# A change to a kernel

A Trainium2 kernel in Tile. Each change is traced through the code before it is run; then its result is given, and at the end why.

## The reference

~~~python
import numpy as np
def setup_inputs():
    batch, heads, seq, dim = 8, 12, 512, 64
    depth = int(np.log2(seq))
    return {
        "Q": np.random.randn(batch, heads, seq, dim).astype(np.float32),
        "K": np.random.randn(batch, heads, seq, dim).astype(np.float32),
        "V": np.random.randn(batch, heads, seq, dim).astype(np.float32),
    }
def reference(Q: np.ndarray, K: np.ndarray, V: np.ndarray) -> np.ndarray:
    batch, heads, seq, dim = Q.shape
    scale = 1.0 / np.sqrt(dim)
    mask = np.zeros((seq, seq))
    for i in range(seq):
        mask[i, i] = 1
        parent = i
        while parent > 0:
            parent = (parent - 1) // 2
            mask[i, parent] = 1
    scores = np.einsum('bhqd,bhkd->bhqk', Q, K) * scale
    scores = scores + (1 - mask) * (-1e9)
    weights = np.exp(scores - np.max(scores, axis=-1, keepdims=True))
    weights = weights / (np.sum(weights, axis=-1, keepdims=True) + 1e-10)
    return np.einsum('bhqk,bhkd->bhqd', weights, V).astype(np.float32)
import numpy as _np_drawn
_drawn = setup_inputs
def setup_inputs():
    _np_drawn.random.seed(105976188)
    return _drawn()
~~~

## The kernel

This version passes the check below.

~~~python
from contextlib import ExitStack
import numpy as np
import ml_dtypes
import concourse.bass as bass
import concourse.tile as tile
from concourse import bass_utils, mybir
from concourse._compat import with_exitstack
CODE = 2048.0
CODE_ROWS = 40
NOUT = 22
BEHIND = 48
UNITS = (
    ("A", 0), ("B", 0), ("L", 3), ("L", 1), ("A", 3), ("B", 3),
    ("T", 0), ("T", 3), ("T", 2), ("T", 1),
    ("A", 2), ("B", 2), ("L", 0), ("L", 2), ("A", 1), ("B", 1),
)
ROWS = {"T": 0, "L": 32, "A": 64, "B": 96}
TOP = 6
TILE2 = (0, 12, 10, 2)
SELF = (2, 3, 2, 3)
ORDER = (2, 0, 3, 1)
PLACE = (1, 3, 0, 2)
def _psum_unit(u):
    return 9 * (u % 2) + u // 2
def _slot_layout(t):
    found = sorted((_psum_unit(u), ROWS[kind]) for u, (kind, s) in enumerate(UNITS) if s == t)
    return [r for _, r in found], [u for u, _ in found]
def _nodes(u0):
    return np.concatenate(
        [4 * (ROWS[kind] + np.arange(32)) + t for kind, t in UNITS[u0:u0 + 4]]
    )
def _path(n):
    return [1.0 if c == "1" else -1.0 for c in bin(n + 1)[3:]]
def _mask_codes():
    k1 = np.zeros((64, 128), np.float32)
    q1 = np.zeros((64, 4, 128), np.float32)
    k2 = np.zeros((64, 128), np.float32)
    q2 = np.zeros((64, 4, 128), np.float32)
    def key(codes, row, bits, col, node):
        path = _path(node)
        assert len(path) <= bits
        codes[row:row + len(path), col] = np.array(path) * CODE
        codes[row + bits, col] = -len(path) * CODE
    def query(codes, row, bits, col, node):
        path = _path(node)[:bits]
        codes[(slice(row, row + len(path)),) + col] = path
        codes[(row + bits,) + col] = 1.0
    for c, node in enumerate(_nodes(TOP)):
        key(k1, 0, 7, c, node)
    for t in range(4):
        for c, node in enumerate(_nodes(TILE2[t])):
            key(k2, 10 * t, 9, c, node)
        for p in range(128):
            node = 4 * p + t
            query(q1, 0, 7, (PLACE[t], p), node)
            if p >= 32:
                query(q2, 10 * (SELF[t] if p < 64 else t), 9, (PLACE[t], p), node)
    return np.concatenate([k1, q1.reshape(64, -1), k2, q2.reshape(64, -1)], axis=1)
EYE = ((0, 1, 2), (2, 3, 2), (6, -2, -1), (0, 3, 2), (1, 2, 1))
def _eye_twice():
    return np.concatenate([np.eye(128, dtype=np.float32)] * 2, axis=1)
@with_exitstack
def kernel_body(
    ctx: ExitStack,
    tc: tile.TileContext,
    Q: bass.AP,
    K: bass.AP,
    V: bass.AP,
    out: bass.AP,
):
    nc = tc.nc
    B, H, S, D = Q.shape
    P = nc.NUM_PARTITIONS
    assert S == 512 and D == 64 and P == 128 and (B * H) % 4 == 0
    scale = float(1.0 / np.sqrt(D))
    NH = B * H
    NQ = NH // 4
    NP = 2 * NQ
    KB, VB = 8, 16
    assert NH % VB == 0
    fp32 = mybir.dt.float32
    bf16 = mybir.dt.bfloat16
    AF = mybir.ActivationFunctionType
    ALU = mybir.AluOpType
    Qr = Q.rearrange("b h (p t) d -> p (b h) (t d)", t=4)
    Kr = K.rearrange("b h (p t) d -> p (b h) (t d)", t=4)
    Vr = V.rearrange("b h (p t) d -> p (b h) (t d)", t=4)
    Or = out.rearrange("b h (p t) d -> p (b h) (t d)", t=4)
    perm_dram = nc.inline_tensor(_eye_twice().astype(ml_dtypes.bfloat16), name="tree_eye")
    code_dram = nc.inline_tensor(
        _mask_codes()[0:CODE_ROWS].astype(ml_dtypes.bfloat16), name="tree_codes"
    )
    ctx.enter_context(tc.manual_schedule())
    consts = ctx.enter_context(tc.tile_pool(name="consts", bufs=1))
    loads = ctx.enter_context(tc.tile_pool(name="loads", bufs=4))
    vloads = ctx.enter_context(tc.tile_pool(name="vloads", bufs=3))
    work = ctx.enter_context(tc.tile_pool(name="work", bufs=4))
    etpool = ctx.enter_context(tc.tile_pool(name="etpool", bufs=3))
    small = ctx.enter_context(tc.tile_pool(name="small", bufs=4))
    opool = ctx.enter_context(tc.tile_pool(name="opool", bufs=NOUT))
    psS = ctx.enter_context(tc.tile_pool(name="psS", bufs=1, space=bass.MemoryType.PSUM))
    psT = ctx.enter_context(tc.tile_pool(name="psT", bufs=1, space=bass.MemoryType.PSUM))
    psO = ctx.enter_context(tc.tile_pool(name="psO", bufs=1, space=bass.MemoryType.PSUM))
    ptile = consts.tile([P, 256], bf16)
    codes = consts.tile([P, 1280], bf16)
    first = {}
    for name, src in (("K", Kr), ("Q", Qr)):
        first[name] = consts.tile([P, 2, 4, D], fp32, name=f"first{name}")
    def first_load(eng, name, src):
        eng.dma_start(
            out=first[name][:, :, :, :].rearrange("p h t d -> p h (t d)"), in_=src[:, 0:2, :]
        )
    first_load(nc.sync, "K", Kr)
    nc.scalar.dma_start(out=ptile[:, :], in_=perm_dram.ap())
    first_load(nc.scalar, "Q", Qr)
    nc.sync.dma_start(out=codes[0:CODE_ROWS, :], in_=code_dram.ap())
    eye = ptile[:, 0:256]
    def eye_blocks(first, x, y):
        return bass.AP(
            eye.tensor, eye.offset + 32 * first,
            [list(eye.ap[0]), [32 * x, 2], [32 * y, 2], [1, 32]],
        )
    qperm, *perms = [eye_blocks(*e) for e in EYE]
    k1code = codes[:, 0:128]
    q1code = codes[:, 128:640]
    k2code = codes[:, 640:768]
    q2code = codes[:, 768:1280]
    idle = consts.tile([P, 512], bf16)
    nc.vector.memset(idle[:, :], 0.0)
    warm = small.tile([P, 1], fp32, name="warm")
    nc.vector.memset(warm[:, :], 0.0)
    nc.scalar.activation(out=warm[:, :], in_=warm[:, :], func=AF.Exp, scale=scale)
    nc.scalar.copy(out=codes[64:64 + CODE_ROWS, :], in_=codes[0:CODE_ROWS, :])
    NV = 2
    NE = 3
    vts, e2s = [], []
    for n in range(NE):
        e2_n = consts.tile([P, 2, 4, 128], bf16, name=f"e2_{n}")
        nc.vector.memset(e2_n[:, :, :, 0:32], 0.0)
        e2s.append(e2_n)
    for n in range(NV):
        vt_n = consts.tile([P, VB, 5, D + 2], bf16, name=f"vt{n}")
        nc.vector.memset(vt_n[:, :, :, D:D + 1], 1.0)
        vts.append(vt_n)
    qsts, ksts, vsts = {}, {}, {}
    issued = {(name, h) for name in ("kst", "qst") for h in (0, 1)}
    qTs, kTs, kqps, obs, ets, ofs = {}, {}, {}, {}, {}, {}
    def load(kept, pool, name, size, src, h0, n):
        b = h0 // size
        issued.update((name, h) for h in range(h0, h0 + n))
        if b not in kept:
            kept[b] = pool.tile([P, size, 4, D], bf16, name=name)
        return nc.gpsimd.dma_start(
            out=kept[b][:, h0 % size:h0 % size + n, :, :].rearrange("p h t d -> p h (t d)"),
            in_=src[:, h0:h0 + n, :],
        )
    def load_k(h0, n):
        return load(ksts, loads, "kst", KB, Kr, h0, n)
    def load_q(h0, n):
        return load(qsts, loads, "qst", KB, Qr, h0, n)
    def load_v(h0, n):
        return load(vsts, vloads, "vst", VB, Vr, h0, n)
    def spread(copy, o, part, h0, h1):
        vt, vst = vts[o % NV], vsts[o]
        assert all(("vst", VB * o + h) in issued for h in range(h0, h1))
        if part < 4:
            first, slot, step = ((2, 0, 3), (2, 2, -1), (1, 3, -3), (1, 1, 1))[part]
            src = vst[32:64, h0:h1, slot, :]
            src = bass.AP(
                src.tensor, src.offset, [list(src.ap[0]), list(src.ap[1]), [step * D, 2], [1, D]]
            )
            dst = vt[32 * part:32 * part + 32, h0:h1, first:first + 3:2, 0:D]
        elif part < 6:
            r = part - 4
            src = vst[64:128, h0:h1, r:3 + r:2, :]
            dst = vt[64 * r:64 * r + 64, h0:h1, 1 + r:4 + r:2, 0:D]
        else:
            j = part - 6
            src = vst[0:32, h0:h1, UNITS[TOP + j][1], :]
            dst = vt[32 * j:32 * j + 32, h0:h1, 0, 0:D]
        return copy(out=dst, in_=src)
    def spread_top(o, h0=0, h1=VB):
        for part in range(6, 10):
            spread(nc.gpsimd.tensor_copy, o, part, h0, h1)
    def transpose_one(dst, i, a, t, units, st, perm):
        step = units[1] - units[0]
        if units[2] - units[1] == step:
            dst = dst[64 * a:64 * a + 64, units[0]:units[3] + 1:step, :]
        else:
            gap = units[2] - units[0]
            dst = dst[64 * a:64 * a + 64, units[0]:units[0] + 2 * gap, :].rearrange(
                "p (x y) c -> p x y c", x=2
            )[:, :, 0:2, :]
        nc.tensor.transpose(
            out=dst, in_=st[2 * i // KB][:, 2 * i % KB + a, t, :], identity=perm
        )
    def transpose(i, halves=(0, 1)):
        if 0 in halves:
            kqps[i] = psT.tile([P, 2, 32, 32], bf16, name="kqp")
        kqp = kqps[i]
        assert all((n, 2 * i + a) in issued for n in ("kst", "qst") for a in range(2))
        for t in range(4 if 0 in halves else 0):
            for a in range(2):
                transpose_one(kqp[:, 0, :, :], i, a, t, _slot_layout(t)[1], ksts, perms[t])
        for x, t in enumerate(ORDER if 1 in halves else ()):
            for a in range(2):
                transpose_one(
                    kqp[:, 1, :, :], i, a, t, [2 * x, 2 * x + 1, 2 * x + 9, 2 * x + 10],
                    qsts, qperm,
                )
    def evac(i):
        kq = work.tile([P, 2, 16, 32], bf16, name="kq")
        kTs[i] = kq[:, 0, :, :]
        qTs[i] = kq[:, 1, :, :].rearrange("p (t u) c -> p t (u c)", t=4)
        src = kqps[i][:, :, 0:18, :]
        src = bass.AP(
            src.tensor, src.offset,
            [list(src.ap[0]), [1024, 2], [32, 8], [9 * 32, 2], [1, 32]],
        )
        nc.vector.tensor_copy(
            out=kq[:, :, :, :].rearrange("p k (x y) c -> p k x y c", y=2), in_=src
        )
    def keys(i, a, u):
        return kTs[i][64 * a:64 * a + 64, u:u + 4, :].rearrange("p u c -> p (u c)")
    def scores1(i):
        sp = psS.tile([P, 2, 512], fp32, name="s1")
        for a in range(2):
            nc.tensor.matmul(
                out=sp[:, a, :], lhsT=k1code[64 * a:64 * a + CODE_ROWS, :],
                rhs=q1code[64 * a:64 * a + CODE_ROWS, :], start=True, stop=False,
            )
        for a in range(2):
            nc.tensor.matmul(
                out=sp[:, a, :], lhsT=keys(i, a, TOP),
                rhs=qTs[i][64 * a:64 * a + 64, :, :].rearrange("p t c -> p (t c)"),
                start=False, stop=True,
            )
        et = etpool.tile([P, 2, 4, 128], bf16, name="e1")
        nc.scalar.activation(
            out=et[:, :, :, :].rearrange("p a t c -> p (a t c)"),
            in_=sp[:, :, :].rearrange("p a c -> p (a c)"),
            func=AF.Exp, scale=scale,
        )
        ets[i] = et
    def scores2(i):
        sp = psS.tile([P, 2, 4, 128], fp32, name="s2")
        flat = sp[:, :, :, :].rearrange("p a t c -> p a (t c)")
        for a in range(2):
            nc.tensor.matmul(
                out=flat[:, a, 32:512], lhsT=k2code[64 * a:64 * a + CODE_ROWS, :],
                rhs=q2code[64 * a:64 * a + CODE_ROWS, 32:512], start=True, stop=False,
            )
        for t, lo, hi in ((2, 32, 192), (0, 192, 256), (3, 288, 448), (1, 448, 512)):
            for a in range(2):
                nc.tensor.matmul(
                    out=flat[:, a, lo:hi], lhsT=keys(i, a, TILE2[t]),
                    rhs=qTs[i][64 * a:64 * a + 64, :, :].rearrange("p t c -> p (t c)")[:, lo:hi],
                    start=False, stop=t == 1,
                )
        nc.scalar.activation(
            out=e2s[i % NE][:, :, :, 32:128].rearrange("p a t c -> p (a t) c"),
            in_=sp[:, :, :, 32:128].rearrange("p a t c -> p (a t) c"),
            func=AF.Exp, scale=scale,
        )
    def values(i):
        if i < NP - 1:
            obs[i] = ob = psO.tile([P, 2, 512], fp32, name="ob")
        else:
            obs[i] = ob = psS.tile([P, 2, 512], fp32, name="s1")
        e1, e2, vt = ets[i], e2s[i % NE], vts[(2 * i // VB) % NV]
        def product(e, a, t, tile_v, lo=0, hi=128, **flags):
            nc.tensor.matmul(
                out=ob[lo:hi, a, 65 * t:65 * t + 65],
                lhsT=e[:, a, PLACE[t], lo:hi],
                rhs=vt[:, 2 * i % VB + a, tile_v, 0:D + 1],
                **flags,
            )
        def halves(a):
            for t in (0, 1):
                product(e2, a, t, 1 + SELF[t], 0, 64, start=False, stop=t == 1)
                product(e2, a, t, 1 + t, 64, 128, start=False, stop=t == 1)
        for a in range(2):
            for t in range(4):
                product(e1, a, t, 0, start=t == 0, stop=False)
            for t in (2, 3):
                product(e2, a, t, 1 + t, start=False, stop=False)
            if i == NP - 1:
                halves(a)
        if i < NP - 1:
            for a in range(2):
                halves(a)
    def norm(i):
        q, r = divmod(i, 2)
        if r == 0:
            ofs[q] = opool.tile([P, 4, 4, D], fp32, name="of")
        o4 = obs[i][:, :, 0:260].rearrange("p a (t c) -> p a t c", c=D + 1)
        rec = small.tile([P, 2, 4, 1], fp32, name="rec")
        for a, n in ((0, 2),) if i < NP - 1 else ((0, 1), (1, 1)):
            nc.vector.reciprocal(out=rec[:, a:a + n, :, :], in_=o4[:, a:a + n, :, D:D + 1])
            nc.vector.tensor_tensor(
                out=ofs[q][:, 2 * r + a:2 * r + a + n, :, :],
                in0=o4[:, a:a + n, :, 0:D],
                in1=rec[:, a:a + n, :, :].to_broadcast([P, n, 4, D]),
                op=ALU.mult,
            )
    def store(eng, q, h0=0, n=4):
        return eng.dma_start(
            out=Or[:, 4 * q + h0:4 * q + h0 + n, :],
            in_=ofs[q][:, h0:h0 + n, :, :].rearrange("p h t d -> p h (t d)"),
        )
    def pool_program():
        ops = [
            (load_k, 2, 2), (load_q, 2, 2), (load_v, 0, 8), (load_k, 4, 4),
            (load_q, 4, 2), (load_q, 6, 2), (load_k, 8, 4), (load_k, 12, 2),
            (load_q, 8, 4), (load_v, 8, 8), (load_k, 14, 2), (load_q, 12, 4),
            (load_q, 16, 8), (load_v, 16, 2), (load_k, 16, 4), (load_v, 18, 2),
            (load_v, 20, 4), (load_v, 24, 8), (load_k, 20, 4), (load_q, 24, 8),
            (load_k, 24, 8), (load_v, 32, 4), (load_v, 36, 4), (load_k, 32, 2),
            (load_v, 40, 8), (load_k, 34, 2), (load_k, 36, 4), (load_q, 32, 8),
        ]
        loaded, stored = 48, 0
        for h in range(40, NH, KB):
            ops += [(load_k, h, KB), (load_q, h, KB)]
            while loaded < min(h + 24, NH):
                ops.append((load_v, loaded, KB))
                loaded += KB
            if True and h % VB == KB:
                ops.append((spread_top, h // VB))
            while 4 * stored + 4 + BEHIND <= h + KB:
                ops.append((store, nc.gpsimd, stored))
                stored += 1
        ops += [(store, nc.gpsimd, q) for q in range(stored, NQ - 1)]
        return ops
    def ready(op, i):
        f, args = op[0], op[1:]
        if f in (load_k, load_q):
            return 2 * (i + 3) >= args[0] + args[1] - 4 * KB
        if f is load_v:
            return 2 * i >= args[0] + args[1] - 3 * VB
        if f is spread_top:
            return 2 * i >= VB * (args[0] + 1 - NV)
        return 2 * i >= 4 * (args[1] + 1)
    BY_VECTOR = {
        0: [(0, 0, 0, 8), (0, 7, 0, 8), (0, 2, 0, 8), (0, 6, 0, 8), (0, 9, 0, 4), (0, 3, 0, 8), (0, 8, 4, 8)],
        1: [(0, 4, 4, 8)],
        2: [(0, 1, 4, 8), (0, 4, 8, 16)],
        3: [(0, 5, 8, 16)],
        4: [(0, 7, 8, 16), (0, 3, 8, 16), (0, 0, 8, 16)],
        6: [(1, 1, 0, 8), (1, 7, 0, 8)],
        7: [(1, 5, 0, 16)],
        8: [(1, 6, 0, 16), (1, 9, 0, 8), (1, 0, 0, 8), (1, 9, 8, 16), (1, 8, 0, 8), (1, 3, 0, 8)],
        9: [(1, 1, 8, 12), (1, 3, 8, 16), (1, 8, 8, 16)],
        10: [(1, 1, 12, 16)],
        11: [(1, 0, 8, 16), (1, 4, 8, 16)],
        13: [(2, 2, 0, 16)],
        14: [(2, 3, 0, 16), (2, 1, 0, 8), (2, 0, 0, 16)],
        15: [(2, 4, 0, 16), (2, 5, 0, 16)],
        17: [(2, 1, 12, 16)],
    }
    BY_SCALAR = {
        0: [(0, 8, 0, 4), (0, 1, 0, 4), (0, 4, 0, 4), (0, 5, 0, 8)],
        2: [(0, 9, 4, 8)],
        3: [(0, 1, 8, 12), (0, 9, 8, 16)],
        4: [(0, 8, 8, 16), (0, 2, 8, 16), (0, 6, 8, 12)],
        5: [(0, 6, 12, 16)],
        6: [(0, 1, 12, 16)],
        7: [(1, 4, 0, 8), (1, 2, 0, 8)],
        10: [(1, 2, 8, 16)],
        12: [(1, 7, 8, 16)],
        13: [(2, 1, 8, 12)],
    }
    STEADY_VECTOR = {2: [(0, 0, 16)], 3: [(1, 0, 16)], 4: [(2, 0, 16)], 5: [(3, 0, 16)], 6: [(4, 0, 16)], 7: [(5, 0, 16)]}
    STEADY_SCALAR = {}
    def spread_by(copy, table, steady, i):
        o, j = divmod(i, 8)
        todo = table.get(i, [])
        if 3 <= o + 1 < NH // VB:
            todo = todo + [(o + 1,) + piece for piece in steady.get(j, [])]
        for args in todo:
            spread(copy, *args)
    program = pool_program()
    def pool(i):
        while program and ready(program[0], i):
            op = program.pop(0)
            op[0](*op[1:])
    def spin(name, n):
        pool, shape = (psS, [P, 2, 512]) if name == "s1" else (psO, [P, 2, 512])
        tile = pool.tile(shape, fp32, name=name)
        for _ in range(n):
            nc.tensor.matmul(
                out=tile[:, 0, :], lhsT=idle[:, 0:128], rhs=idle[:, :], start=True, stop=True
            )
    spin("s1", 9)
    for kept, name, src in ((ksts, "kst", "K"), (qsts, "qst", "Q")):
        kept[0] = loads.tile([P, KB, 4, D], bf16, name=name)
        nc.vector.tensor_copy(out=kept[0][:, 0:2, :, :], in_=first[src][:, :, :, :])
    FIRST = ['XKSQ', 'SKXQDVAT', 'SVAKQ', 'STV', 'SKQV', 'STVD', 'SVT', 'SVKQ', 'SVDKQX']
    pool(-1)
    transpose(0)
    evac(0)
    done, valued = 1, False
    for i in range(NP + 1):
        steps = FIRST[i] if i < len(FIRST) else "SVT"
        for step in steps:
            if step == "S" and i < NP:
                scores1(i)
                scores2(i)
            if step == "V" and i >= 1:
                values(i - 1)
                norm(i - 1)
                valued = True
            if step == "T" and done < NP:
                transpose(done)
                evac(done)
                done += 1
            if step == "K":
                transpose(done, (0,))
            if step == "Q":
                transpose(done, (1,))
                evac(done)
                done += 1
            if step == "X":
                spin("s1" if valued else "ob", 2)
            if step == "D":
                spread_by(nc.vector.tensor_copy, BY_VECTOR, STEADY_VECTOR, i)
            if step == "A":
                spread_by(nc.scalar.copy, BY_SCALAR, STEADY_SCALAR, i)
        if "D" not in steps:
            spread_by(nc.vector.tensor_copy, BY_VECTOR, STEADY_VECTOR, i)
        if "A" not in steps:
            spread_by(nc.scalar.copy, BY_SCALAR, STEADY_SCALAR, i)
        pool(i)
        if i == NP - 1:
            store(nc.sync, NQ - 1, 0, 2)
    assert not program
    store(nc.sync, NQ - 1, 2, 1)
    store(nc.scalar, NQ - 1, 3, 1)
_INS = ['Q', 'K', 'V']
_OUTS = [((8, 12, 512, 64), 'float32')]
def kernel(**inputs):
    import numpy as _np
    import concourse.bacc as _bacc
    import concourse.tile as _tile
    from concourse import mybir as _mybir
    from concourse.bass_utils import run_bass_kernel_spmd as _run
    nc = _bacc.Bacc("TRN2", target_bir_lowering=False, num_devices=1)
    arrays, args = {}, []
    for name in _INS:
        a = _np.ascontiguousarray(inputs[name])
        if a.dtype.kind in "iu":
            a = a.astype(_np.int64)
        arrays[f"in_{name}_dram"] = a
        args.append(nc.dram_tensor(f"in_{name}_dram", a.shape, _mybir.dt.from_np(a.dtype), kind="ExternalInput").ap())
    for i, (shape, dtype) in enumerate(_OUTS):
        dt = _mybir.dt.from_np(_np.dtype(dtype))
        args.append(nc.dram_tensor(f"out_{i}_dram", shape, dt, kind="ExternalOutput").ap())
    with _tile.TileContext(nc) as tc:
        kernel_body(tc, *args)
    r = _run(nc, [arrays], core_ids=[0])
    got = tuple(r.results[0][f"out_{i}_dram"] for i in range(len(_OUTS)))
    return got[0]
~~~

## The check

Each version is built for the chip and then run in the instruction-level simulator with its race detector on. The run must end, and the outputs must be finite and agree with the reference within bounds. A version can fail by a data race, a semaphore race, a deadlock, NaN or inf, wrong values, a read of memory that it has not written, or a refusal by the build. The simulator fills memory that was never written with NaN and refuses most reads of bytes that still belong to an earlier tile. Tile gives a tile its slot at its first write; tiles of one tag take their slots in the order in which the code first writes them, while other ready work may be reordered; a deadlock over slots is found when the kernel is built.

## Change 1, to the kernel above

~~~diff
--- before.py
+++ after.py
@@ -7,8 +7,9 @@
 from concourse._compat import with_exitstack
 CODE = 2048.0
 CODE_ROWS = 40
-NOUT = 22
-BEHIND = 48
+NOUT = 11
+BEHIND = 64
+COARSE = range(4, 12)
 UNITS = (
     ("A", 0), ("B", 0), ("L", 3), ("L", 1), ("A", 3), ("B", 3),
     ("T", 0), ("T", 3), ("T", 2), ("T", 1),
@@ -77,6 +78,7 @@
     NQ = NH // 4
     NP = 2 * NQ
     KB, VB = 8, 16
+    GP = KB // 2
     assert NH % VB == 0
     fp32 = mybir.dt.float32
     bf16 = mybir.dt.bfloat16
@@ -85,6 +87,7 @@
     Qr = Q.rearrange("b h (p t) d -> p (b h) (t d)", t=4)
     Kr = K.rearrange("b h (p t) d -> p (b h) (t d)", t=4)
     Vr = V.rearrange("b h (p t) d -> p (b h) (t d)", t=4)
+    Qc = Q.rearrange("b h (p s) d -> (b h p) (s d)", s=16)
     Or = out.rearrange("b h (p t) d -> p (b h) (t d)", t=4)
     perm_dram = nc.inline_tensor(_eye_twice().astype(ml_dtypes.bfloat16), name="tree_eye")
     code_dram = nc.inline_tensor(
@@ -94,7 +97,7 @@
     consts = ctx.enter_context(tc.tile_pool(name="consts", bufs=1))
     loads = ctx.enter_context(tc.tile_pool(name="loads", bufs=4))
     vloads = ctx.enter_context(tc.tile_pool(name="vloads", bufs=3))
-    work = ctx.enter_context(tc.tile_pool(name="work", bufs=4))
+    work = ctx.enter_context(tc.tile_pool(name="work", bufs=2))
     etpool = ctx.enter_context(tc.tile_pool(name="etpool", bufs=3))
     small = ctx.enter_context(tc.tile_pool(name="small", bufs=4))
     opool = ctx.enter_context(tc.tile_pool(name="opool", bufs=NOUT))
@@ -103,6 +106,7 @@
     psO = ctx.enter_context(tc.tile_pool(name="psO", bufs=1, space=bass.MemoryType.PSUM))
     ptile = consts.tile([P, 256], bf16)
     codes = consts.tile([P, 1280], bf16)
+    qcoarse = consts.tile([P, 2, 4, 4, 32], bf16)
     first = {}
     for name, src in (("K", Kr), ("Q", Qr)):
         first[name] = consts.tile([P, 2, 4, D], fp32, name=f"first{name}")
@@ -142,6 +146,13 @@
         vt_n = consts.tile([P, VB, 5, D + 2], bf16, name=f"vt{n}")
         nc.vector.memset(vt_n[:, :, :, D:D + 1], 1.0)
         vts.append(vt_n)
+    def head(i, a):
+        g, x = divmod(i, GP)
+        return KB * g + GP * a + x if g in COARSE else 2 * i + a
+    def code_order(rows):
+        for n, code in enumerate((q1code, q2code)):
+            src = code[rows:rows + CODE_ROWS, :].rearrange("r (t p x) -> r x t p", t=4, x=4)
+            nc.gpsimd.tensor_copy(out=qcoarse[rows:rows + CODE_ROWS, n, :, :, :], in_=src)
     qsts, ksts, vsts = {}, {}, {}
     issued = {(name, h) for name in ("kst", "qst") for h in (0, 1)}
     qTs, kTs, kqps, obs, ets, ofs = {}, {}, {}, {}, {}, {}
@@ -157,7 +168,16 @@
     def load_k(h0, n):
         return load(ksts, loads, "kst", KB, Kr, h0, n)
     def load_q(h0, n):
-        return load(qsts, loads, "qst", KB, Qr, h0, n)
+        if h0 // KB not in COARSE:
+            return load(qsts, loads, "qst", KB, Qr, h0, n)
+        assert n == KB
+        g = h0 // KB
+        issued.update(("qst", h) for h in range(h0, h0 + n))
+        qsts[g] = loads.tile([P, 2, 16, D], bf16, name="qst")
+        return nc.gpsimd.dma_start(
+            out=qsts[g][:, :, :, :].rearrange("p g s d -> p g (s d)"),
+            in_=Qc[32 * h0:32 * (h0 + n), :].rearrange("(g r) c -> r g c", g=2),
+        )
     def load_v(h0, n):
         return load(vsts, vloads, "vst", VB, Vr, h0, n)
     def spread(copy, o, part, h0, h1):
@@ -182,7 +202,7 @@
     def spread_top(o, h0=0, h1=VB):
         for part in range(6, 10):
             spread(nc.gpsimd.tensor_copy, o, part, h0, h1)
-    def transpose_one(dst, i, a, t, units, st, perm):
+    def transpose_one(dst, a, units, src, perm):
         step = units[1] - units[0]
         if units[2] - units[1] == step:
             dst = dst[64 * a:64 * a + 64, units[0]:units[3] + 1:step, :]
@@ -191,77 +211,119 @@
             dst = dst[64 * a:64 * a + 64, units[0]:units[0] + 2 * gap, :].rearrange(
                 "p (x y) c -> p x y c", x=2
             )[:, :, 0:2, :]
-        nc.tensor.transpose(
-            out=dst, in_=st[2 * i // KB][:, 2 * i % KB + a, t, :], identity=perm
-        )
+        nc.tensor.transpose(out=dst, in_=src, identity=perm)
     def transpose(i, halves=(0, 1)):
+        g, x = divmod(i, GP)
+        coarse = g in COARSE
         if 0 in halves:
             kqps[i] = psT.tile([P, 2, 32, 32], bf16, name="kqp")
         kqp = kqps[i]
-        assert all((n, 2 * i + a) in issued for n in ("kst", "qst") for a in range(2))
+        assert all(("kst", head(i, a)) in issued for a in range(2))
+        assert all(("qst", h) in issued for h in (range(KB * g, KB * g + KB) if coarse else (2 * i, 2 * i + 1)))
         for t in range(4 if 0 in halves else 0):
             for a in range(2):
-                transpose_one(kqp[:, 0, :, :], i, a, t, _slot_layout(t)[1], ksts, perms[t])
-        for x, t in enumerate(ORDER if 1 in halves else ()):
+                transpose_one(
+                    kqp[:, 0, :, :], a, _slot_layout(t)[1], ksts[g][:, head(i, a) % KB, t, :], perms[t]
+                )
+        for y, t in enumerate(ORDER if 1 in halves else ()):
             for a in range(2):
-                transpose_one(
-                    kqp[:, 1, :, :], i, a, t, [2 * x, 2 * x + 1, 2 * x + 9, 2 * x + 10],
-                    qsts, qperm,
-                )
+                if coarse:
+                    transpose_one(
+                        kqp[:, 1, :, :], a, [y // 2 + 9 * (y % 2) + 2 * h for h in range(4)],
+                        qsts[g][:, a, 4 * x + t, :], eye[:, 0:128],
+                    )
+                else:
+                    transpose_one(
+                        kqp[:, 1, :, :], a, [2 * y, 2 * y + 1, 2 * y + 9, 2 * y + 10],
+                        qsts[g][:, 2 * i % KB + a, t, :], qperm,
+                    )
+    kqgs = {}
     def evac(i):
-        kq = work.tile([P, 2, 16, 32], bf16, name="kq")
-        kTs[i] = kq[:, 0, :, :]
-        qTs[i] = kq[:, 1, :, :].rearrange("p (t u) c -> p t (u c)", t=4)
+        g, x = divmod(i, GP)
+        if x == 0:
+            kqgs[g] = work.tile([P, GP, 2, 16, 32], bf16, name="kq")
         src = kqps[i][:, :, 0:18, :]
         src = bass.AP(
             src.tensor, src.offset,
             [list(src.ap[0]), [1024, 2], [32, 8], [9 * 32, 2], [1, 32]],
         )
         nc.vector.tensor_copy(
-            out=kq[:, :, :, :].rearrange("p k (x y) c -> p k x y c", y=2), in_=src
+            out=kqgs[g][:, x, :, :, :].rearrange("p k (x y) c -> p k x y c", y=2), in_=src
         )
     def keys(i, a, u):
-        return kTs[i][64 * a:64 * a + 64, u:u + 4, :].rearrange("p u c -> p (u c)")
+        g, x = divmod(i, GP)
+        return kqgs[g][64 * a:64 * a + 64, x, 0, u:u + 4, :].rearrange("p u c -> p (u c)")
+    def columns(g, whole, lo, hi):
+        whole = whole.rearrange("p (x c) -> p x c", x=4)
+        if g in COARSE:
+            return whole[:, :, lo // 4:hi // 4]
+        return whole.rearrange("p x c -> p (x c)")[:, lo:hi]
+    def queries(i, a, lo, hi):
+        g, x = divmod(i, GP)
+        rows = slice(64 * a, 64 * a + 64)
+        if g in COARSE:
+            return kqgs[g][rows, :, 1, 4 * x:4 * x + 4, :].rearrange("p x t c -> p x (t c)")[
+                :, :, lo // 4:hi // 4
+            ]
+        return kqgs[g][rows, x, 1, :, :].rearrange("p u c -> p (u c)")[:, lo:hi]
+    def query_codes(i, a, n, lo, hi):
+        g = i // GP
+        rows = slice(64 * a, 64 * a + CODE_ROWS)
+        if g in COARSE:
+            whole = qcoarse[rows, n, :, :, :].rearrange("p x t c -> p (x t c)")
+        else:
+            whole = (q1code, q2code)[n][rows, :]
+        return columns(g, whole, lo, hi)
     def scores1(i):
+        g = i // GP
         sp = psS.tile([P, 2, 512], fp32, name="s1")
         for a in range(2):
             nc.tensor.matmul(
-                out=sp[:, a, :], lhsT=k1code[64 * a:64 * a + CODE_ROWS, :],
-                rhs=q1code[64 * a:64 * a + CODE_ROWS, :], start=True, stop=False,
+                out=columns(g, sp[:, a, :], 0, 512), lhsT=k1code[64 * a:64 * a + CODE_ROWS, :],
+                rhs=query_codes(i, a, 0, 0, 512), start=True, stop=False,
             )
         for a in range(2):
             nc.tensor.matmul(
-                out=sp[:, a, :], lhsT=keys(i, a, TOP),
-                rhs=qTs[i][64 * a:64 * a + 64, :, :].rearrange("p t c -> p (t c)"),
-                start=False, stop=True,
+                out=columns(g, sp[:, a, :], 0, 512), lhsT=keys(i, a, TOP),
+                rhs=queries(i, a, 0, 512), start=False, stop=True,
             )
         et = etpool.tile([P, 2, 4, 128], bf16, name="e1")
-        nc.scalar.activation(
-            out=et[:, :, :, :].rearrange("p a t c -> p (a t c)"),
-            in_=sp[:, :, :].rearrange("p a c -> p (a c)"),
-            func=AF.Exp, scale=scale,
-        )
+        if g in COARSE:
+            dst = et[:, :, :, :].rearrange("p a t (c x) -> p a (t c) x", x=4)
+            src = sp[:, :, :].rearrange("p a (x c) -> p a c x", x=4)
+        else:
+            dst = et[:, :, :, :].rearrange("p a t c -> p (a t c)")
+            src = sp[:, :, :].rearrange("p a c -> p (a c)")
+        nc.scalar.activation(out=dst, in_=src, func=AF.Exp, scale=scale)
         ets[i] = et
     def scores2(i):
+        g = i // GP
         sp = psS.tile([P, 2, 4, 128], fp32, name="s2")
         flat = sp[:, :, :, :].rearrange("p a t c -> p a (t c)")
         for a in range(2):
             nc.tensor.matmul(
-                out=flat[:, a, 32:512], lhsT=k2code[64 * a:64 * a + CODE_ROWS, :],
-                rhs=q2code[64 * a:64 * a + CODE_ROWS, 32:512], start=True, stop=False,
+                out=columns(g, flat[:, a, :], 32, 512), lhsT=k2code[64 * a:64 * a + CODE_ROWS, :],
+                rhs=query_codes(i, a, 1, 32, 512), start=True, stop=False,
             )
         for t, lo, hi in ((2, 32, 192), (0, 192, 256), (3, 288, 448), (1, 448, 512)):
             for a in range(2):
                 nc.tensor.matmul(
-                    out=flat[:, a, lo:hi], lhsT=keys(i, a, TILE2[t]),
-                    rhs=qTs[i][64 * a:64 * a + 64, :, :].rearrange("p t c -> p (t c)")[:, lo:hi],
-                    start=False, stop=t == 1,
+                    out=columns(g, flat[:, a, :], lo, hi), lhsT=keys(i, a, TILE2[t]),
+                    rhs=queries(i, a, lo, hi), start=False, stop=t == 1,
                 )
-        nc.scalar.activation(
-            out=e2s[i % NE][:, :, :, 32:128].rearrange("p a t c -> p (a t) c"),
-            in_=sp[:, :, :, 32:128].rearrange("p a t c -> p (a t) c"),
-            func=AF.Exp, scale=scale,
-        )
+        dst, src = e2s[i % NE][:, :, :, 32:128], sp[:, :, :, 32:128]
+        if g in COARSE:
+            src = sp[:, :, :, :].rearrange("p a x (t c) -> p a t c x", t=4)[:, :, :, 8:32, :]
+            pieces = [
+                (dst[:, a, :, :].rearrange("p t (c x) -> p t c x", x=4), src[:, a, :, :, :])
+                for a in range(2)
+            ]
+        else:
+            pieces = [
+                (dst.rearrange("p a t c -> p (a t) c"), src.rearrange("p a t c -> p (a t) c"))
+            ]
+        for dst, src in pieces:
+            nc.scalar.activation(out=dst, in_=src, func=AF.Exp, scale=scale)
     def values(i):
         if i < NP - 1:
             obs[i] = ob = psO.tile([P, 2, 512], fp32, name="ob")
@@ -272,7 +334,7 @@
             nc.tensor.matmul(
                 out=ob[lo:hi, a, 65 * t:65 * t + 65],
                 lhsT=e[:, a, PLACE[t], lo:hi],
-                rhs=vt[:, 2 * i % VB + a, tile_v, 0:D + 1],
+                rhs=vt[:, head(i, a) % VB, tile_v, 0:D + 1],
                 **flags,
             )
         def halves(a):
@@ -290,23 +352,37 @@
             for a in range(2):
                 halves(a)
     def norm(i):
-        q, r = divmod(i, 2)
-        if r == 0:
-            ofs[q] = opool.tile([P, 4, 4, D], fp32, name="of")
+        g = i // GP
+        if i % GP == 0:
+            ofs[g] = opool.tile([P, KB, 4, D], fp32, name="of")
         o4 = obs[i][:, :, 0:260].rearrange("p a (t c) -> p a t c", c=D + 1)
         rec = small.tile([P, 2, 4, 1], fp32, name="rec")
+        first, last = head(i, 0) % KB, head(i, 1) % KB
         for a, n in ((0, 2),) if i < NP - 1 else ((0, 1), (1, 1)):
             nc.vector.reciprocal(out=rec[:, a:a + n, :, :], in_=o4[:, a:a + n, :, D:D + 1])
+            if n == 2:
+                dst = ofs[g][:, first:last + 1:last - first, :, :]
+            else:
+                dst = ofs[g][:, first + a:first + a + 1, :, :]
             nc.vector.tensor_tensor(
-                out=ofs[q][:, 2 * r + a:2 * r + a + n, :, :],
+                out=dst,
                 in0=o4[:, a:a + n, :, 0:D],
                 in1=rec[:, a:a + n, :, :].to_broadcast([P, n, 4, D]),
                 op=ALU.mult,
             )
     def store(eng, q, h0=0, n=4):
+        h = 4 * q + h0
         return eng.dma_start(
-            out=Or[:, 4 * q + h0:4 * q + h0 + n, :],
-            in_=ofs[q][:, h0:h0 + n, :, :].rearrange("p h t d -> p h (t d)"),
+            out=Or[:, h:h + n, :],
+            in_=ofs[h // KB][:, h % KB:h % KB + n, :, :].rearrange("p h t d -> p h (t d)"),
+        )
+    def store_pair(eng, i, a=0, n=2):
+        h0, h1 = head(i, 0), head(i, 1)
+        heads = slice(h0, h1 + 1, h1 - h0) if n == 2 else slice(head(i, a), head(i, a) + 1)
+        rows = slice(heads.start % KB, heads.start % KB + heads.stop - heads.start, heads.step)
+        return eng.dma_start(
+            out=Or[:, heads, :],
+            in_=ofs[h0 // KB][:, rows, :, :].rearrange("p h t d -> p h (t d)"),
         )
     def pool_program():
         ops = [
@@ -315,8 +391,8 @@
             (load_q, 8, 4), (load_v, 8, 8), (load_k, 14, 2), (load_q, 12, 4),
             (load_q, 16, 8), (load_v, 16, 2), (load_k, 16, 4), (load_v, 18, 2),
             (load_v, 20, 4), (load_v, 24, 8), (load_k, 20, 4), (load_q, 24, 8),
-            (load_k, 24, 8), (load_v, 32, 4), (load_v, 36, 4), (load_k, 32, 2),
-            (load_v, 40, 8), (load_k, 34, 2), (load_k, 36, 4), (load_q, 32, 8),
+            (load_k, 24, 8), (load_v, 32, 8), (load_k, 32, 4), (code_order, 0),
+            (load_k, 36, 4), (load_q, 32, 8), (code_order, 64), (load_v, 40, 8),
         ]
         loaded, stored = 48, 0
         for h in range(40, NH, KB):
@@ -324,22 +400,27 @@
             while loaded < min(h + 24, NH):
                 ops.append((load_v, loaded, KB))
                 loaded += KB
-            if True and h % VB == KB:
+            if h % VB == KB:
                 ops.append((spread_top, h // VB))
             while 4 * stored + 4 + BEHIND <= h + KB:
                 ops.append((store, nc.gpsimd, stored))
                 stored += 1
-        ops += [(store, nc.gpsimd, q) for q in range(stored, NQ - 1)]
+        ops += [(store, nc.gpsimd, q) for q in range(stored, NQ - 2)]
+        ops += [(store_pair, nc.gpsimd, i) for i in (NP - 4, NP - 3)]
         return ops
     def ready(op, i):
         f, args = op[0], op[1:]
         if f in (load_k, load_q):
-            return 2 * (i + 3) >= args[0] + args[1] - 4 * KB
+            return 2 * done >= args[0] + args[1] - 4 * KB
+        if f is code_order:
+            return True
         if f is load_v:
             return 2 * i >= args[0] + args[1] - 3 * VB
         if f is spread_top:
             return 2 * i >= VB * (args[0] + 1 - NV)
-        return 2 * i >= 4 * (args[1] + 1)
+        if f is store_pair:
+            return i > args[1]
+        return i >= GP * (args[1] // 2 + 1)
     BY_VECTOR = {
         0: [(0, 0, 0, 8), (0, 7, 0, 8), (0, 2, 0, 8), (0, 6, 0, 8), (0, 9, 0, 4), (0, 3, 0, 8), (0, 8, 4, 8)],
         1: [(0, 4, 4, 8)],
@@ -352,9 +433,10 @@
         9: [(1, 1, 8, 12), (1, 3, 8, 16), (1, 8, 8, 16)],
         10: [(1, 1, 12, 16)],
         11: [(1, 0, 8, 16), (1, 4, 8, 16)],
-        13: [(2, 2, 0, 16)],
-        14: [(2, 3, 0, 16), (2, 1, 0, 8), (2, 0, 0, 16)],
-        15: [(2, 4, 0, 16), (2, 5, 0, 16)],
+        13: [(2, 2, 0, 8)],
+        14: [(2, 3, 0, 16), (2, 1, 0, 8)],
+        15: [(2, 0, 0, 16), (2, 4, 0, 16)],
+        16: [(2, 5, 0, 16), (2, 2, 8, 16)],
         17: [(2, 1, 12, 16)],
     }
     BY_SCALAR = {
@@ -394,13 +476,15 @@
     for kept, name, src in ((ksts, "kst", "K"), (qsts, "qst", "Q")):
         kept[0] = loads.tile([P, KB, 4, D], bf16, name=name)
         nc.vector.tensor_copy(out=kept[0][:, 0:2, :, :], in_=first[src][:, :, :, :])
+    TWICE = (12, 14)
     FIRST = ['XKSQ', 'SKXQDVAT', 'SVAKQ', 'STV', 'SKQV', 'STVD', 'SVT', 'SVKQ', 'SVDKQX']
+    done = 1
     pool(-1)
     transpose(0)
     evac(0)
-    done, valued = 1, False
+    valued = False
     for i in range(NP + 1):
-        steps = FIRST[i] if i < len(FIRST) else "SVT"
+        steps = FIRST[i] if i < len(FIRST) else "SVTT" if i in TWICE else "SVT"
         for step in steps:
             if step == "S" and i < NP:
                 scores1(i)
@@ -431,10 +515,10 @@
             spread_by(nc.scalar.copy, BY_SCALAR, STEADY_SCALAR, i)
         pool(i)
         if i == NP - 1:
-            store(nc.sync, NQ - 1, 0, 2)
+            store_pair(nc.sync, NP - 2)
     assert not program
-    store(nc.sync, NQ - 1, 2, 1)
-    store(nc.scalar, NQ - 1, 3, 1)
+    store_pair(nc.sync, NP - 1, 0, 1)
+    store_pair(nc.scalar, NP - 1, 1, 1)
 _INS = ['Q', 'K', 'V']
 _OUTS = [((8, 12, 512, 64), 'float32')]
 def kernel(**inputs):
~~~

### Trace

1. The diff in order.
- `NOUT` 22→11, `BEHIND` 48→64, `COARSE = range(4, 12)`.
- `GP` = 4; `Qc` is a DRAM view of Q with 16 nodes per row; `work` has 2 buffers; new constant `qcoarse`.
- `head` and `code_order` are new; `load_q` has a coarse branch on tag `qst`.
- `transpose_one`, `transpose` and `evac` now fill `kqgs`, one `kq` tile per four pairs.
- `columns`, `queries`, `query_codes`, `scores1`, `scores2` rewrite matmul and Exp patterns on `s1` and `s2`.
- `values` indexes `vt` by `head(i, a)`.
- `norm`, `store`, `store_pair` use `of` tiles of 8 heads.
- Pool program, `ready`, the spread tables, `TWICE` and the tail stores change.

2. Coarse Q layout. Does the loaded row match the head? `Qc` has 32 rows per head. Group g loads 256 rows as `(g r) c -> r g c`, so partition r, half a, holds head 8g+4a+r//32 and nodes 16p+s. `head` gives `KB * g + GP * a + x`, with x equal to r//32. The DMA is issued by gpsimd; the Trainium skill's DMA page ties a casting DMA to that engine. The tile `[P, 2, 16, D]` is 4096 bytes, like the other `qst` tiles.

3. Coarse transpose. For pair slot x, s=4x+t, so the node is 4(4p+x)+t. The destination units are `y // 2 + 9 * (y % 2) + 2 * h`. For y=3 they are 10, 12, 14, 16: a uniform step of 2. `evac` maps PSUM unit 9·(u%2)+u//2 to u, so u=4h+y. All units lie in 0–7 or 9–16, which is what `evac` reads. Runs are 32 bf16 elements on 4-byte boundaries, which the skill's PSUM page requires for 2-byte transposes.

4. `queries` takes `[rows, :, 1, 4 * x:4 * x + 4, :]`, giving columns (x', place, p) for P=4p+x'. `code_order` rearranges `(t p x) -> r x t p`: the same order. Bounds 32, 192, 256, 288, 448, 512 all divide by 4, and lo=32 becomes 8, which is p≥8, or P≥32. The Exp of `scores2` reads c from 8 to 31 of each place, all written by the code matmul on 8:128. The write goes back to `(c x)`, which is P. These agree.

5. A coarse score reads all four slots of `kqgs[g]`. Are they written by S(16)? `done` after i=0..8 is 2, 4, 5, 6, 7, 8, 9, 10, 11; then 12, 13, 14 after i=9..11; 16 after i=12; 17, 19, 20 after i=13..15. S(16) sees pairs 0..19 done. Later S(i) sees i+4, so S(20) has pairs up to 23. Sufficient.

6. Do two `kq` slots suffice? `evac(20)` is issued in i=16 after S(16), and takes the slot of group 3, last read by S(15). `evac(16)` comes in i=13, after group 2's last read S(11); `evac(8)` comes in i=6, after S(3). No later reader blocks an evac.

7. `qcoarse`: `code_order(0)` follows `load_k(32,4)`, ready at done≥2, so i=0. `load_q(32,8)` and `code_order(64)` need done≥4, so i=1. Both precede S(16). Rows 0–39 and 64–103 are written, and exactly those are read.

8. Pool order. For b=5, `load_k(40)` waits until done≥8, after the readers of b=1. `load_k(32,4)` is queued at i=0, before transposes 2 and 3 of b=0, but what those transposes need (K and Q of heads 4–7) stands ahead of it in the queue. No gate for h is later than i=h/2−12, long before the group's first transpose. Stores s=(h−64)/4 become ready at h/2−28. No cycle appears.

9. Spreads for o=2. Part 1 is 0–8, 8–12, 12–16; part 2 is 0–8, 8–16; parts 0, 3, 4, 5 are whole. The piece of i=17 is heads 12–16, needed first by pair 20. Pairs 16–19 use heads 0–7 of the block, ready after i=16.

10. Space, in bytes per partition: consts 37504, loads 32768, vloads 24576, work 16384, etpool 6144, opool 90112, small about 256; total 207744. About 208 KiB is 212992, so it fits.

11. `norm`. NH=96, so NP=48. For i<47 the destination is `first:last + 1:last - first`. Pair 16 gives rows 0 and 4; pair 46 gives 2 and 6. Right. For i=47 the loop is `((0, 1), (1, 1))` and n is 1, so `dst = ofs[g][:, first + a:first + a + 1, :, :]`. Group 11 is coarse: head(47,0)=91, head(47,1)=95, so first=3, last=7. With a=0 row 3 is written. With a=1 row first+1=4 is written, though the second head's row is 7.

12. Is row 7 of `ofs[11]` written elsewhere? Pair 44 writes 0, 4; pair 45 writes 1, 5; pair 46 writes 2, 6; pair 47 writes 3, 4. Row 7 has no writer. `store_pair(nc.scalar, NP - 1, 1, 1)` has heads 95:96 and rows 7:8, so it reads row 7. `opool` has 11 slots and group 11 is the twelfth tile, so it sits on a freed slot holding an earlier group's output. Those bytes still belong to that earlier tile and the read is refused.

13. Remaining tail. `store(21)` is ready at i=44, after norm(43); `store_pair(44)` and `(45)` at i=45 and 46; 46 at i=47. The stray write to row 4 comes after pair 44's store was issued, and Tile orders that pair. `assert not program` holds.

14. Ranking: layout, slots, space and pool order close. The row-7 read is certain on every schedule and comes at the last store. Were the refusal absent, head 95 would carry another head's result, which is only the secondary reading. The forecast is a read of bytes this tile never wrote.

Verdict before the run: it reads memory that it has not written, or goes out of bounds (chance of passing: 3 in 100).

### Result

The version read memory that it had not written, or went out of bounds.

~~~text
RuntimeError: Attempt to read data for sbuf tensor of_3191 (id: 161) accessed memory that's potentially conflicting with
  - of_293 (line 357, id: 33)
~~~

## Trying a fix

Step 12 found it: `of_3191` is likely `ofs[11]`, and `of_293` likely the old tile in its slot, `ofs[0]`. Step 11's `first + a` must become the row of `head(i, a)`, which `store_pair` already reads; no other printed row index repeats the slip.

~~~diff
--- before.py
+++ after.py
@@ -364,5 +364,6 @@
                 dst = ofs[g][:, first:last + 1:last - first, :, :]
             else:
-                dst = ofs[g][:, first + a:first + a + 1, :, :]
+                row = head(i, a) % KB
+                dst = ofs[g][:, row:row + 1, :, :]
             nc.vector.tensor_tensor(
                 out=dst,
~~~

For pair 47 the two writes now land in rows 3 and 7, the rows that the last two stores read. Pairs 44 to 47 then fill all eight rows of `ofs[11]`, and row 4 keeps head 92. No tile, byte or instruction is added. The remaining risk is wrong values in the coarse layout, hidden until the run ends; the recounted column order, spreads and gates agree. Chance of passing: 93 in 100.

The patched version passed the check.

The pass confirms that writing each head of pair 47 to its own row cures the fault, with no order added and no part of the change given up; the patched version was not run on a chip. The forecast's rows 3 and 7, and head 92 kept in row 4, agree with the code. The check compared all outputs, so the forecast's risk of wrong values in the coarse layout did not materialise. No other printed line needs the same repair.

## Why change 1 failed

The rule, from the simulator's check: a store must not read bytes still held by an earlier tile, so every row that a store reads needs a writer in its own tile. In the original kernel a pair's heads were adjacent, so `2 * r + a` was right for both.

On a chip the code implies harm (not run): head 95 would receive stale data, likely head 7's result.

The trace in hindsight. The forecast was right. Steps 11 and 12 decided it, and both hold. The recount of `done` (11 after i=8, 20 after i=15), the constants' 37504 bytes and the total of 207744 agree with the code. The failing run does not test the wrong result for head 95 that step 14 expects without the refusal. The patched version keeps the coarse layout, the two `kq` slots and the pool order that steps 2 to 9 closed, and it passes in the simulator; that settles nothing about a chip.

To carry over. When a change makes a pair's two heads non-adjacent, check every special-case branch, the last pair's above all, for an index that still adds 1 for the second head, and match each stored row with its writer.
